# A change to a kernel

A Trainium2 kernel in Tile. Each change is traced through the code before it is run; then its result is given, and at the end why.

## The inputs

From the reference program:

~~~python
D_MODEL = 1024
BATCH = 1
SEQ = 256
DEPTH = 2
CHUNK = 64
EPS = 1e-6
ROPE_BASE = 10000.0
RET_HEADS = 4
RET_DIM = 128
RET_VDIM = 128
ATT_HEADS = 8
ATT_DIM = 64
ATT_LEFT_CHUNKS = 8
REL_CLIP = 128
REL_SIZE = CHUNK - 1 + REL_CLIP + 1
SB_HEADS = 16
SB_DIM = 64
SB_BLOCK = 128
N_EXPERTS = 16
N_GROUPS = 4
TOP_K = 2
D_EXPERT = 512
N_EVEN = (DEPTH + 1) // 2
N_ODD = DEPTH // 2
RET_W = RET_HEADS * RET_DIM
RET_VW = RET_HEADS * RET_VDIM
ATT_W = ATT_HEADS * ATT_DIM
EVEN_IN = 2 * RET_W + 2 * RET_VW + 3 * ATT_W
EVEN_MIX = RET_VW + ATT_W
EVEN_SPLITS = (RET_W, 2 * RET_W, 2 * RET_W + RET_VW, 2 * RET_W + 2 * RET_VW,
               2 * RET_W + 2 * RET_VW + ATT_W, 2 * RET_W + 2 * RET_VW + 2 * ATT_W)
SB_W = SB_HEADS * SB_DIM
ODD_IN = 3 * SB_W
HEAD_DIM = 64
ROPE_DIM = HEAD_DIM // 4
ROPE_THETA = 500000.0
Q_BLOCK = 128
FOX_HEADS = D_MODEL // (2 * HEAD_DIM)
NSA_HEADS = D_MODEL // (2 * HEAD_DIM)
NSA_KV_GROUPS = 2
NSA_HPG = NSA_HEADS // NSA_KV_GROUPS
def setup_inputs(seed=0):
    out = dict(first_inputs(seed))
    for name, value in second_inputs(seed + 1).items():
        if name != "x":
            out[name + "_2"] = value
    return out
def setup_inputs(seed=0):
    import zlib
    import numpy as np
    out = dict(_drawn_inputs(seed))
    spreads = {}
    factors = {'att_q_norm_g': 8.0,
     'att_k_norm_g': 3.837,
     'ev_cmp_pos_k_2': 29.431,
     'ev_cmp_pos_v_2': 4.089,
     'od_lambda_2': 8.0,
     'od_subln_g_2': 64.0,
     'att_rel_bias': 3.241}
    for name, (base, spread) in spreads.items():
        noise = np.random.default_rng([zlib.crc32(name.encode()), seed]).standard_normal(out[name].shape)
        drawn = base * np.exp(spread * noise) if base else spread * noise
        out[name] = __import__('jax').numpy.asarray(drawn.astype(out[name].dtype))
    for name, factor in factors.items():
        out[name] = (out[name] * factor).astype(out[name].dtype)
    return out
~~~

## The kernel

This version passes the check below. Parts that the changes do not touch are left out, as marked.

~~~python
import math
from collections import deque
from contextlib import ExitStack, contextmanager
import numpy as np
import concourse.bass as bass
import concourse.tile as tile
from concourse import mybir
from concourse._compat import with_exitstack
F32 = mybir.dt.float32
F32R = mybir.dt.float32r
BF16 = mybir.dt.bfloat16
I32 = mybir.dt.int32
# ... lines 13 to 16 left out
DRAM = bass.MemoryType.DRAM
P = 128
D = 1024
S = 256
# ... lines 21 to 29 left out
FIRST = 2
# ... lines 31 to 34 left out
NE = 16
# ... lines 36 to 46 left out
def _pack(parts):
# ... lines 48 to 55 left out
    return np.ascontiguousarray(np.concatenate(cols, axis=1)), offs
def shape_constants():
    i = np.arange(P)
    r, q = i[:, None], i[None, :]
    qpos = i[:, None] + 128 * np.arange(2)[None, :]
    cmpm = np.where(16 * np.arange(16)[None, None, :] + 31 <= qpos[:, :, None], 0.0, NEG)
    cmpm[:, :, 15] = NEG
    inv2 = (500000.0 ** (-np.arange(0, 16, 2, dtype=np.float64) / 16)).astype(np.float32)
    keep, ko = _pack([
        ("ident", np.eye(P)),
        ("inv2", np.tile(inv2[None, :], (P, 1))),
        ("ones", np.ones((P, P))),
        ("before", np.tile(np.concatenate([np.arange(4)[None, :] > np.arange(4)[:, None],
                                           np.arange(4)[None, :] < np.arange(4)[:, None]], axis=1).reshape(1, 32), (P, 1))),
# ... lines 70 to 76 stand in the diff
    ])
    masks, _ = _pack([
        ("causal", np.where(q <= r, 0.0, NEG)),
        ("stick", np.where(r < q, 0.0, NEG)),
        ("chunk", np.where(q // 64 <= r // 64, 0.0, NEG)),
        ("lexc", r < q),
    ])
    sums, _ = _pack([
        ("nlinc", -1.0 * (r <= q)),
        ("nones", -np.ones((P, P))),
        ("nuinc", -1.0 * (r >= q)),
    ])
    t = np.arange(S)
    ret = np.zeros((P, 4, 256))
# ... lines 91 to 99 left out
    idx = np.clip(255 - u, -63, 128) + 63
    hot = (np.arange(192)[:, None] == idx[None, :]).astype(np.float32)
# ... lines 102 to 108 left out
class Net:
    def __init__(self, ctx, tc, I, C, ko, fo):
        self.tc, self.nc, self.I, self.C = tc, tc.nc, I, C
# ... lines 112 to 114 left out
        self.gp = en(tc.tile_pool(name="gp", bufs=1))
        self.ring = en(tc.tile_pool(name="ring", bufs=RING))
        self.hl = en(tc.tile_pool(name="hl", bufs=HL))
        self.sp = en(tc.tile_pool(name="sp", bufs=2))
        self.htp = en(tc.tile_pool(name="ht", bufs=1))
        self.turn, self.nload = [self.ring] * RING, 0
        self.ps = en(tc.tile_pool(name="ps", bufs=8, space=PSUM))
        self.dram = en(tc.tile_pool(name="dram", bufs=1, space=DRAM))
# ... lines 123 to 127 left out
    def shared(self, name):
        with self.tc.tile_pool(name=name, bufs=SHARED, reuse_waits="tile") as self.xr:
# ... lines 130 to 151 left out
    def bank(self, shape, name="bk", dt=F32):
        t = self.ps.tile([P, 512], dt, tag="bk", name=name)
        n = int(np.prod(shape[1:]))
        v = t[:, :n]
        if len(shape) == 3:
            v = v.rearrange("p (a b) -> p a b", a=shape[1])
        elif len(shape) == 4:
            v = v.rearrange("p (a b c) -> p a b c", a=shape[1], b=shape[2])
        return v[: shape[0]]
# ... lines 161 to 164 left out
        ps = self.bank([P, 4, P], name="warm")
# ... lines 166 to 169 left out
    def copy(self, out, in_):
        self.flip ^= 1
        if self.flip:
            self.nc.scalar.copy(out, in_)
        else:
            self.nc.vector.tensor_copy(out, in_)
    def split(self, src, hi, lo):
        self.nc.scalar.copy(hi, src)
        self.nc.vector.tensor_tensor(lo, src, hi.bitcast(F32), op=ALU.subtract)
    def load(self, src):
        if len(src.shape) == 4:
            raw = self.slot([P, src.shape[2], src.shape[3]])
            for g in range(2):
                self.nc.sync.dma_start(raw[64 * g:64 * g + 64], src[g])
            return raw
        return self.fetch(self.slot([P, src.shape[0] // P, src.shape[1]]), src)
    def slot(self, shape):
# ... lines 187 to 194 stand in the diff
        a, b = src.shape[1:]
        w = self.hl.tile([P, 2, a, b], F32R, tag="w", name="hl")
        pin(self.nc.scalar.copy(w[:, 0], src))
        pin(self.nc.vector.tensor_tensor(w[:, 1], src, w[:, 0].bitcast(F32), op=ALU.subtract))
# ... lines 199 to 203 left out
    def plan_rows(self, W, ks=None):
# ... lines 205 to 214 left out
    def plan_out(self, W, order=None, halves=()):
# ... lines 216 to 225 left out
    def plan_ffn(self, l):
        def raw(w, f):
# ... lines 228 to 230 left out
            sl = (slice(None), slice(b, b + 1)) if w == "ffn_wd_2" else \
# ... lines 232 to 244 left out
        I = self.I
# ... lines 246 to 288 left out
    def split_ahead(self, n):
        if self.hold:
            n = 1 if n > AHEAD else self.pre
        while len(self.split_units) < n and self.stream and self.stream[0] is not None \
                and (self.live < HL or not self.split_units):
            W, key, src, sl = self.stream.popleft()
# ... lines 295 to 298 left out
    def prefetch(self, n):
        for e in list(self.stream)[:n]:
            if e is None:
                return
            W, key, src, sl = e
# ... lines 304 to 323 left out
    def mm3(self, out, lt, rt, start, stop, pinned=False):
        (lh, ll), (rh, rl) = lt, rt
        mm = self.nc.tensor.matmul
        pin = self.tc.keep_in_program_order if pinned else lambda i: i
        pin(mm(out, lh, rh, start=start, stop=False))
        pin(mm(out, lh, rl, start=False, stop=False))
        pin(mm(out, ll, rh, start=False, stop=stop))
# ... lines 331 to 345 left out
    def step(self, w):
# ... lines 347 to 381 left out
    def lin_rows(self, hT, W, evac):
# ... lines 383 to 386 left out
        for t in range(2):
            ps = self.bank([P, n], name="lin")
            for k0 in range(0, nk, ku):
# ... lines 390 to 392 left out
                for k in range(k0, k0 + ku):
                    sl = (slice(None), k, slice(128 * t, 128 * t + 128))
# ... lines 395 to 421 left out
    def mean_square(self, src, t, out=None):
# ... lines 423 to 436 left out
        ps = self.bank([P, 4, P], name="tr")
# ... lines 438 to 440 left out
    def norm_cols(self, ps, hT, t, k0, A=None, B=None, both=False):
        nc = self.nc
        V, Sc = nc.vector, nc.scalar
        sl = (slice(None), slice(k0, k0 + 4), slice(128 * t, 128 * t + 128))
# ... lines 445 to 450 left out
            f = self.sp.tile([P, 4, P], F32, tag="e1", name="hTf")
# ... lines 452 to 463 left out
        f = self.sp.tile([P, 4, P], F32, tag="e1", name="hTf")
# ... lines 465 to 473 left out
        V.tensor_tensor(lo, f, hi.bitcast(F32), op=ALU.subtract)
    def norm_tile(self, src, ts, xn, tx, hT, t, A=None, B=None):
# ... lines 476 to 479 left out
    def norm_T(self, src, A, B=None, hT=None):
        xn = self.sp.tile([P, 2, D], F32, tag="xn", name="xn", bufs=1)
        hT = hT or self.hT_tiles()
# ... lines 483 to 495 left out
    def norm_raw(self, ap, A, hT=None, after=None, warm=0):
        rs = ap.tile([P, 2], F32, name="rs")
        hT = hT or self.hT_tiles()
# ... lines 499 to 513 left out
        ps = self.bank([P, S], name="rsb")
# ... lines 515 to 518 left out
        self.nc.scalar.activation(R, ps, AF.Copy, scale=scale)
# ... lines 520 to 526 left out
    def rows_T(self, rows, oT, k0, n, t, scale=None):
# ... lines 528 to 530 left out
        ps = self.bank([P, n, P], name="trr")
        for k in range(n):
            self.tr(ps[:, k, :], rows[:, 128 * k:128 * k + 128])
        sl = (slice(None), slice(k0, k0 + n), slice(128 * t, 128 * t + 128))
# ... lines 535 to 543 left out
        nc, I = self.nc, self.I
# ... lines 545 to 551 left out
        self.tok = self.gp.tile([P, 2], BF16, name="tok")
# ... lines 553 to 562 left out
        cc = self.sp.tile([8, P], F32, tag="gt", name="cc")
# ... lines 564 to 570 left out
        I = self.I
        v = self.sp.tile([P, P], F32, tag="e2", name="v1")
# ... lines 573 to 577 left out
        ps = self.bank([P, P], name="vt")
# ... lines 579 to 581 left out
        nc, I = self.nc, self.I
# ... lines 583 to 588 left out
        nc.vector.tensor_copy(self.tok, self.k("tok"))
# ... lines 590 to 609 left out
        mk = self.sp.tile([P, 4 * P], F32, tag="e2", name="mk")
# ... lines 611 to 618 left out
        self.modc, self.moda, self.gate = [], [], {}
# ... lines 620 to 633 left out
        nc, I = self.nc, self.I
        for l, w, half in [self.ada_todo.popleft() for _ in range(n)]:
            if w in (2, 5) and half == 0:
                self.gate[l, w] = self.sp.tile([P, D], F32, tag="gate", name="gate")
# ... lines 638 to 640 left out
                row = self.sp.tile([P, 512], F32, tag="gt", name="adarow")
# ... lines 642 to 656 left out
                row = self.sp.tile([P, 512], F32, tag="gt", name="adarow")
# ... lines 658 to 687 left out
    def out_start(self, oT, W, ks, parts, order=None):
# ... lines 689 to 735 left out
                tmp = self.sp.tile([P, 512], F32, tag="gt" if t else "e2", name="gt2")
# ... lines 737 to 741 left out
    def post_norm(self, ps, t, gbc, rs=None, out=None):
# ... lines 743 to 750 left out
            tmp.append(self.sp.tile([P, 512], F32, tag="e2", name="gt2"))
# ... lines 752 to 764 left out
        g = self.sp.tile([P, D], F32, tag="gate", name="gain")
# ... lines 766 to 770 left out
    def add_mask(self, ps, mask, stop=True):
# ... lines 772 to 774 left out
        pin = self.tc.keep_in_program_order
        ps = [self.bank([P, 384], name="sc") for _ in qk]
# ... lines 777 to 780 left out
    def att_rows(self, ap, ps, more=None, mask=None, scale=1.0, tag=""):
# ... lines 782 to 792 left out
        for t, sl in ((0, slice(0, 128)), (1, slice(128, 384))):
# ... lines 794 to 796 left out
    def p_T(self, ap, p, bufs=2):
        ps = self.bank([P, 384], name="pT")
# ... lines 799 to 805 left out
        mm = self.nc.tensor.matmul
# ... lines 807 to 809 left out
    def weights_rows(self, ap, ps, more=None, mask=None, gate=None):
        V = self.nc.vector
# ... lines 812 to 815 left out
        for t, cs in ((0, slice(0, 128)), (1, slice(128, 384))):
# ... lines 817 to 826 left out
    def rel_setup(self, ap):
        nc, I = self.nc, self.I
        hot = self.sp.tile([96, 2, 384], F32, tag="xn", name="hot", bufs=1)
# ... lines 830 to 833 left out
        pt = self.bank([96, 2, 8], name="rbT")
        for a in range(2):
            self.tr(pt[:, a, :], rb[:, 96 * a:96 * a + 96])
        rbT = self.sp.tile([96, 2, 8], F32, tag="gt", name="rbT")
# ... lines 838 to 841 left out
        ext = self.sp.tile([8, 384], F32, tag="gt", name="rbE")
# ... lines 843 to 845 left out
    def mixer0(self):
        nc, I = self.nc, self.I
        W = I["even_w_in"][0]
        fo = self.fo
        with self.phase("m0") as ap:
            oT = ap.tile([P, KD, S], F32R, name="oTh"), ap.tile([P, KD, S], F32R, name="oTl")
            ft = self.room()[:, 0:self.C["first"].shape[1]]
# ... lines 853 to 859 left out
            xn = self.sp.tile([P, 2, D], F32, tag="xn", name="xn", bufs=1)
# ... lines 861 to 891 left out
                    t1 = self.sp.tile([P, 4, 2, 64], F32, tag="e1", name="e1")
                    t2 = self.sp.tile([P, 4, 2, 64], F32, tag="e2", name="e2")
# ... lines 894 to 909 left out
                    sq = self.sp.tile([P, 512], F32, tag="e1", name="e1")
                    nc.scalar.activation(sq, ps, AF.Square)
                    ss = self.sp.tile([P, 8], F32, tag="ss8", name="ss8")
# ... lines 913 to 916 left out
                    qn = self.sp.tile([P, 8, 64], F32, tag="e2", name="e2")
# ... lines 918 to 930 left out
            def begun():
                ps = {}
                def half(c, k0, units, done):
                    for t in range(2):
                        if (c, t) not in ps:
                            ps[c, t] = self.bank([P, 512], name="lin")
                        for j in range(2):
                            wh, wl = units[j]
                            for k in range(2):
                                kk = k0 + 2 * j + k
                                sl = (slice(None), kk, slice(128 * t, 128 * t + 128))
# ... lines 942 to 978 left out
            def ret_out(h):
                sl = slice(128 * h, 128 * h + 128)
# ... lines 981 to 984 left out
                sq = self.sp.tile([P, 512], F32, tag="e1", name="e1")
# ... lines 986 to 989 left out
                g = self.sp.tile([P, 4, 128], F32, tag="e2", name="e2")
# ... lines 991 to 1034 left out
        V = nc.vector
# ... lines 1036 to 1040 left out
        ps = self.bank([P, 4, 4], name="abp")
# ... lines 1042 to 1047 left out
        rwa = self.sp.tile([P, KD, NE], F32, tag="gt", name="rwa")
        self.rwp = self.sp.tile([P, KD, 2, NE], F32R, tag="e1", name="rwp")
        V.tensor_tensor(rwa, self.rw, A.unsqueeze(2).to_broadcast([P, KD, NE]), op=ALU.mult)
        hi, lo = self.rwp[:, :, 0, :], self.rwp[:, :, 1, :]
        self.tc.keep_in_program_order(nc.scalar.copy(hi, rwa))
        V.tensor_tensor(lo, rwa, hi.bitcast(F32), op=ALU.subtract)
        rwb = self.sp.tile([P, KD, NE], F32, tag="gt", name="rwb")
        V.tensor_tensor(rwb, self.rw, B.unsqueeze(2).to_broadcast([P, KD, NE]), op=ALU.mult)
# ... lines 1056 to 1059 left out
    def moe(self, l):
        nc, I, tc = self.nc, self.I, self.tc
        V = nc.vector
        mm = nc.tensor.matmul
        A, B = self.scale_shift(l, 1)
        with self.phase(f"moe{l}", MOE_RING, True) as mp:
# ... lines 1066 to 1068 left out
            pin = tc.keep_in_program_order
            rbias = self.rbias
            gate = self.gate[l, 5]
            slots = self.k("slots")
            kept = self.sp.tile([P, 4, 256], F32R, tag="gate", name="kept")
            xn = self.sp.tile([P, 2, D], F32, tag="xn", name="xn", bufs=1)
# ... lines 1075 to 1082 stand in the diff
                for k in range(KD):
                    for i in range(2):
                        mm(ps, rwp[:, k, :, :].rearrange("p a e -> p (a e)"), hT[i][:, k, 128 * t:128 * t + 128],
                           start=k + i == 0, stop=k + i == KD)
                lg[t] = self.sp.tile([2 * NE, P], F32, tag="gt", name="lg")
                nc.scalar.copy(lg[t], ps)
            def scored(t):
                pl = self.bank([P, NE], name="rlT")
                mm(pl, lg[t], self.fold, start=True, stop=True)
                V.scalar_tensor_tensor(sc[:, t, :], pl, rs[t], rb, op0=ALU.mult, op1=ALU.add)
            def parts(t):
                for c in range(2):
                    sl = (slice(None), t, slice(512 * c, 512 * c + 512))
                    hi, lo = (e[sl].rearrange("p (k q) -> p k q", k=4) for e in (xh, xl))
# ... lines 1097 to 1107 stand in the diff
                self.warm(WARM[t])
            for t in range(2):
                scored(t)
# ... lines 1111 to 1117 stand in the diff
                c = self.sp.tile([P, n, 4, 8], F32, tag="gt", name=nm + "c")
                own = val.unsqueeze(3).to_broadcast([P, n, 4, 4])
                other = val.unsqueeze(2).to_broadcast([P, n, 4, 4])
                V.tensor_tensor(c[:, :, :, 0:4], other, own, op=ALU.is_gt)
                V.tensor_tensor(c[:, :, :, 4:8], other, own, op=ALU.is_ge)
                m = self.k("before").rearrange("p (a b) -> p a b", a=4).unsqueeze(1).to_broadcast([P, n, 4, 8])
                V.tensor_tensor(c, c, m, op=ALU.mult)
                r = mp.tile([P, n, 4], F32, name=nm + "r")
                V.tensor_reduce(r, c, axis=AX.X, op=ALU.add)
                return r
            sel4 = sel.rearrange("p t (g e) -> p (t g) e", e=4)
            pair = mp.tile([P, 8, 6], F32, name="pair")
# ... lines 1130 to 1146 left out
            rk = mp.tile([P, 2, 16], F32, name="rk")
# ... lines 1148 to 1152 left out
            cnt = mp.tile([1, 8], F32, name="cnt")
            V.tensor_reduce(cnt, pc.rearrange("p (a b) -> p a b", b=2), axis=AX.X, op=ALU.max)
            V.tensor_scalar(cnt[:, 0:FIRST], cnt[:, 0:FIRST], 32.0, None, op0=ALU.add)
            V.tensor_reduce(cnt[:, 0:1], cnt, axis=AX.X, op=ALU.max)
            cnti = mp.tile([1, 8], I32, name="cnti")
            V.tensor_copy(cnti, cnt)
            cs = mp.tile([P, 2, 16], F32, name="cs")
            V.tensor_tensor(cs, sc, pick, op=ALU.mult)
            den = mp.tile([P, 2], F32, name="den")
            V.tensor_reduce(den, cs, axis=AX.X, op=ALU.add)
            V.reciprocal(den, den)
            V.tensor_tensor(cs, cs, den.unsqueeze(2).to_broadcast([P, 2, 16]), op=ALU.mult)
# ... lines 1165 to 1183 stand in the diff
                for b0 in range(k0, k1, 2):
                    ph = self.bank([P, 2, 256], name="ph")
                    for b in range(2):
                        for i, (t, xx) in enumerate(((0, xh), (0, xl), (1, xh), (1, xl))):
                            pin(mm(ph[:, b, :], xx[:, t, 128 * (b0 + b):128 * (b0 + b) + 128], oneh[t],
                                   start=i == 0, stop=i == 3))
                    for b in range(2):
                        k = b0 + b
# ... lines 1192 to 1231 stand in the diff
                        o = out[:, 4:8, :]
                        V.tensor_tensor(o, pt, self.ab[:, 0, b, :].unsqueeze(2).to_broadcast([P, 4, n]), op=ALU.mult)
                        V.tensor_tensor(o, o, self.ab[:, 1, b, :].unsqueeze(2).to_broadcast([P, 4, n]), op=ALU.add)
                        continue
# ... lines 1236 to 1263 stand in the diff
                pg = self.bank([P, 512], name="pg")
                pu = self.bank([P, 512], name="pu")
                for w, pp in ((W[0], pg), (W[1], pu)):
                    for k in range(KD):
                        if p == 0 and w is W[0] and k == 4:
                            gather(4, 8)
                        for j in range(2):
                            pin(mm(pp[64 * j:64 * j + 64, :], hg[0][:, p % 2, k, 64 * j:64 * j + 64], w[j][k // 4][:, k % 4, :],
                                   start=k == 0, stop=k == KD - 1, tile_position=(0, 64 * j)))
                if between:
                    between()
                if p == 0:
                    indices()
# ... lines 1277 to 1300 stand in the diff
                V.tensor_copy(out, pt)
            def scatter(py, t, c, Sm, eh, el):
                mm(py, Sm, eh, start=True, stop=False)
                mm(py, Sm, el, start=False, stop=True)
                xs = self.x[:, t, 512 * c:512 * c + 512]
                V.tensor_tensor(xs, xs, py, op=ALU.add)
            def down(W, hidT, Sm, ws, last=False):
                eo = self.htp.tile([P, 4, 512], F32R, tag="hThi", name="eo")
                po = [self.bank([P, 512], name="po") for c in range(2)]
                for k0 in (0, 2):
                    for c in range(2):
                        for k in range(k0, k0 + 2):
                            for j in range(2):
                                pin(mm(po[c][64 * j:64 * j + 64, :], hidT[:, k, 64 * j:64 * j + 64],
# ... lines 1315 to 1321 left out
                for c in range(2):
                    cs = slice(512 * c, 512 * c + 512)
                    of = self.sp.tile([P, 512], F32, tag="gt", name="of")
                    V.scalar_tensor_tensor(of, po[c], ws, gate[:, cs], op0=ALU.mult, op1=ALU.mult)
                    if last and c:
                        back(1)
                    nc.scalar.copy(eh[c], of)
                    lo = V.tensor_tensor(el[c], of, eh[c].bitcast(F32), op=ALU.subtract)
                    if last:
                        pin(lo)
                    if last and c == 0:
                        self.table("natural_log_exp_and_others")
                self.pending = back
                if last:
                    back(3)
# ... lines 1337 to 1355 stand in the diff
                src = hd.rearrange("p (b q k) -> p b k q", b=2, k=2)
                for k in range(4):
                    self.tr(pt[:, k, :], src[:, k // 2, k % 2, :])
                nc.scalar.activation(hidT, pt[:, :, 0:64], AF.Silu)
                V.tensor_tensor(hidT, hidT, pt[:, :, 64:128], op=ALU.mult)
                return Sm, ws
            def more_down(W, hidT, Sm, ws):
                po = self.bank([P, 512], name="po")
                for k in range(4):
                    for i in range(4):
                        j, c = i % 2, i // 2
                        mm(po[32 * i:32 * i + 32, :], hidT[:, k, 32 * j:32 * j + 32],
                           W[2][j][k // 2][:, k % 2, 512 * c:512 * c + 512], start=k == 0, stop=k == 3,
                           tile_position=(0, 32 * i))
                of = self.sp.tile([P, 512], F32, tag="gt", name="of")
                for c in range(2):
                    h = slice(64 * c, 64 * c + 64)
                    V.scalar_tensor_tensor(of[h, :], po[h, :], ws[h, :], gate[h, 512 * c:512 * c + 512], op0=ALU.mult,
                                           op1=ALU.mult)
                eh, el = (self.sp.tile([P, 512], F32R, tag="e1", name="eoa") for i in range(2))
                self.split(of, eh, el)
                for c in range(2):
                    h = slice(64 * c, 64 * c + 64)
# ... lines 1379 to 1443 stand in the diff
                if p < FIRST:
                    down(W, *up(p, W))
                    continue
                count = nc.values_load(cnti[0:1, p:p + 1], min_val=0, max_val=S, engines=engines)
# ... lines 1448 to 1454 stand in the diff
    def mixer1(self):
        nc, I = self.nc, self.I
        W = I["odd_w_in"][0]
        V, Sc = nc.vector, nc.scalar
        mm = nc.tensor.matmul
        with self.phase("m1", 1) as ap:
            oT = ap.tile([P, KD, S], F32R, name="oTh"), ap.tile([P, KD, S], F32R, name="oTl")
# ... lines 1462 to 1473 left out
            us = self.sp.tile([P, 5, 384], F32R, tag="xn", name="us", bufs=1)
# ... lines 1475 to 1491 left out
                    u = self.sp.tile([P, 384], F32, tag="e1", name="u")
# ... lines 1493 to 1518 left out
            pin = self.tc.keep_in_program_order
            first = self.sp.tile([P, 2, P], F32, tag="e2", name="sums")
# ... lines 1521 to 1535 left out
    def rope_setup(self):
        nc = self.nc
        V = nc.vector
        with self.tc.tile_pool(name="rp", bufs=1) as rp:
# ... lines 1540 to 1570 left out
        V, G = self.nc.vector, self.nc.gpsimd
        cos, sin = (a[:, t, :].unsqueeze(1).to_broadcast([P, nh, 8]) for a in self.trig)
        x1, x2 = view[:, :, 0:8], view[:, :, 8:16]
        a = self.sp.tile([P, 4, nh, 8], F32, tag="e2", name="rope")
# ... lines 1575 to 1580 left out
    def mixer2(self):
        nc, I = self.nc, self.I
        V, Sc, G = nc.vector, nc.scalar, nc.gpsimd
        mm = nc.tensor.matmul
        W = I["ev_w_in_2"][0]
        with self.phase("m2") as ap:
# ... lines 1587 to 1607 left out
            def rows(c0, n, more=None):
                def evac(t, ps):
                    self.scaled(R[:, t, c0 - 1536:c0 - 1536 + n], ps, rs[:, t:t + 1])
                    if more is not None:
                        more(t)
                return self.lin_rows(hT, W[:, c0:c0 + n], evac)
# ... lines 1614 to 1637 left out
                qs = self.sp.tile([P, 4, 2, 64], F32, tag="gt", name="qs")
# ... lines 1639 to 1653 left out
            def forget():
# ... lines 1655 to 1664 left out
                pg = self.bank([72, S], name="fall")
# ... lines 1666 to 1671 left out
            def compressed():
# ... lines 1673 to 1683 left out
                for i, (nm, c0) in enumerate((("k", 520), ("v", 648))):
                    px = self.bank([P, 2, 2, 64], name="cx")
# ... lines 1686 to 2013 left out
            def rows(t, hT):
                units.extend(self.unit(W) for W in (wg, wg, wu, wu) if t == 0)
                pairs.append(self.bank([P, 2, 256], name="pr"))
                for j in range(2):
                    for i in range(2):
                        wh, wl = units[2 * i + j]
                        for k in range(4):
                            sl = (slice(None), 4 * j + k, slice(128 * t, 128 * t + 128))
                            self.mm3(pairs[t][:, i, :], (hT[0][sl], hT[1][sl]), (wh[:, k, :], wl[:, k, :]),
                                     i + j + k == 0, i + j == 2 and k == 3)
                        if t:
                            self.free()
# ... lines 2026 to 2046 left out
            def up(f):
                pp = [self.bank([P, 2, 256], name="pgu") for _ in range(2)]
                for i, W in enumerate((wg, wu)):
                    wh, wl = self.unit(W)
                    for k in range(KD):
                        mm(pp[i], wh[:, k, :], both[:, :, k, :], start=k == 0, stop=False)
                        mm(pp[i][:, 0, :], wl[:, k, :], hi[:, k, :], start=False, stop=k == KD - 1)
                    self.free()
                g, u = (ap.tile([P, 256], F32, tag=n, name=n, bufs=3) for n in "gu")
                if not rsb:
                    rsb.append(self.spread(ap, rs))
                for i, e in enumerate((g, u)):
                    Sc.copy(e, pp[i][:, 1, :])
                    V.tensor_tensor(e, pp[i][:, 0, :], e, op=ALU.add)
                    if i == 0:
                        V.tensor_tensor(g, g, rsb[0], op=ALU.mult)
                        Sc.activation(g, g, AF.Silu)
                V.tensor_tensor(g, g, u, op=ALU.mult)
                gh = ap.tile([P, 256], F32R, tag="gh", name="gh", bufs=6)
                gl = ap.tile([P, 256], F32R, tag="gl", name="gl", bufs=6)
                self.split(g, gh, gl)
                act[f] = gh, gl
# ... lines 2069 to 2151 left out
def kernel(**inputs):
# ... lines 2153 to 2161 left out
    C = {}
    for name, a in consts.items():
        arrays[f"const_{name}"] = a
        C[name] = nc.dram_tensor(f"const_{name}", a.shape, F32, kind="ExternalInput").ap()
# ... lines 2166 to 2170 left out
~~~

## The check

Each version is built for the chip and then run in the instruction-level simulator with its race detector on. The run must end, and the outputs must be finite and agree with the reference within bounds. A version can fail by a data race, a semaphore race, a deadlock, NaN or inf, wrong values, a read of memory that it has not written, or a refusal by the build. The simulator fills memory that was never written with NaN and refuses most reads of bytes that still belong to an earlier tile. Tile gives a tile its slot at its first write; tiles of one tag take their slots in the order in which the code first writes them, while other ready work may be reordered; a deadlock over slots is found when the kernel is built. The race detector takes semaphore waits and drains, with what follows from them, as order. Queue order serves between TensorE's matmuls and transposes, except in the row-tile case below; on another engine it does not order a compute instruction's write after an earlier compute instruction's read, whatever the distance. It also counts as data races, when nothing orders them, two engines on one PSUM bank and 32-partition quadrant, reads included; two matmuls from different row tiles of one tiling mode into one bank and quadrant; and two Pool instructions in which different Q7 cores both read or both write the same 16 partitions, the cores being counted from each operand's start partition. A wait on an engine's compute instruction covers its earlier compute instructions. Most reads of SBUF or PSUM bytes last written under another tensor's name are refused, padding included.

## Change 1, to the kernel above

~~~diff
--- before.py
+++ after.py
@@ -70,7 +70,7 @@
         ("selfox", np.arange(72)[:, None] % 64 == np.arange(8)[None, :]),
         ("head16", i[:, None] // 16 == np.arange(8)[None, :]),
         ("sum32", i[:, None] % 32 == np.arange(32)[None, :]),
-        ("tok", i[:, None] + 128 * np.arange(2)[None, :]),
+        ("tok", 1 + i[:, None] + 128 * np.arange(2)[None, :]),
         ("slots", np.tile(np.arange(1, 257), (P, 1))),
         ("cmpm", cmpm.reshape(P, 32)),
         ("even", np.concatenate([r == 2 * np.arange(64)[None, :], r == 2 * np.arange(64)[None, :] + 1], axis=1)),
@@ -187,8 +187,8 @@
         pool = self.turn[self.nload % len(self.turn)]
         self.nload += 1
         return pool.tile(shape, F32, tag="hTlo" if pool is self.htp else "w", name="w")
-    def fetch(self, raw, src, rows="(k p) n -> p k n"):
-        self.nc.sync.dma_start(raw, src.rearrange(rows, p=P))
+    def fetch(self, raw, src, rows="(k p) n -> p k n", by=None):
+        (by or self.nc.sync).dma_start(raw, src.rearrange(rows, p=P))
         return raw
     def wsplit(self, src):
         pin = self.tc.keep_in_program_order
@@ -1075,8 +1075,7 @@
             hT = self.hT_tiles()
             rwp, rb = self.rwp, self.rb
             sc = mp.tile([P, 2, 16], F32, name="sc")
-            xh = mp.tile([P, 2, D], F32R, name="xh")
-            xl = mp.tile([P, 2, D], F32R, name="xl")
+            xh, xl = (mp.tile([P, 2, D + NE], F32R, tag=n, name=n)[:, :, 0:D] for n in ("xh", "xl"))
             lg, rs = {}, {}
             def logits(t):
                 ps = self.bank([2 * NE, P], name="rl")
@@ -1097,11 +1096,12 @@
                     src = xn[sl].rearrange("p (q k) -> p k q", k=4)
                     pin(nc.scalar.copy(hi, src))
                     pin(nc.gpsimd.tensor_tensor(lo, src, hi.bitcast(F32), op=ALU.subtract))
+            xd = self.dram.tile([S, D + NE], F32, name="xd")
             for t in range(2):
                 for k0 in (0, 4):
                     self.norm_cols(self.norm_turn(self.x, t, k0), hT, t, k0)
                 rs[t] = self.norm_rows(self.x, t, xn, t)
-            xd = self.dram.tile([S, D], F32, name="xd")
+                pin(nc.gpsimd.dma_start(xd[128 * t:128 * t + 128, 0:D], xn[:, t, :]))
             parts(0)
             for t in range(2):
                 logits(t)
@@ -1111,7 +1111,6 @@
             self.warm(WARM[2])
             nc.scalar.activation(sc, sc, AF.Sigmoid)
             parts(1)
-            nc.gpsimd.dma_start(xd.rearrange("(t p) d -> p t d", p=P), xn)
             sel = mp.tile([P, 2, 16], F32, name="sel")
             V.tensor_tensor(sel, sc, rbias.unsqueeze(1).to_broadcast([P, 2, 16]), op=ALU.add)
             def rank(val, n, nm):
@@ -1165,19 +1164,17 @@
             ch = mp.tile([P, 2, 16], F32R, name="ch")
             cl = mp.tile([P, 2, 16], F32R, name="cl")
             self.split(cs, ch, cl)
+            nc.gpsimd.dma_start(xd[:, D:].rearrange("(t p) e -> p t e", p=P), cs)
             def hot(ps, c0, n):
                 m, ohs = 2 * len(ps), []
                 io = slots[:, c0:c0 + n].unsqueeze(1).to_broadcast([P, m, n])
                 for t in range(2):
-                    if m == 4:
-                        oh = kept[:, t, :].rearrange("p (e s) -> p e s", e=m)
-                    else:
-                        oh = mp.tile([P, m, n], F32R, tag=f"oh{m}{t}", name="oh")
+                    oh = kept[:, t, :].rearrange("p (e s) -> p e s", e=m)
                     e = rk[:, t, 2 * ps[0]:2 * ps[0] + m].unsqueeze(2).to_broadcast([P, m, n])
                     V.tensor_tensor(oh, e, io, op=ALU.is_equal)
                     ohs.append(oh.rearrange("p e s -> p (e s)"))
                 return ohs
-            hg = []
+            hg, own_places = [], []
             def gather(k0, k1):
                 if not hg:
                     hg.append(self.sp.tile([P, 2, KD, P], F32, tag="xn", name="hg", bufs=1))
@@ -1192,40 +1189,45 @@
                         nc.scalar.activation(hg[0][:, :, k, :], ph[:, b, :].rearrange("p (a c) -> p a c", a=2), AF.Identity,
                                              scale=self.ab[:, 0, k // 4, k % 4:k % 4 + 1],
                                              bias=self.ab[:, 1, k // 4, k % 4:k % 4 + 1])
-            ones_of, idx, got = [], mp.tile([P, 16], I32, name="idx"), []
+            oneh, ones_of, idx, got = [], [], mp.tile([P, 14], I32, name="idx"), []
+            number = mp.tile([P, 14], F32, name="number")
             def tokens_of():
                 for h in range(2):
                     for t in range(2):
-                        o = self.sp.tile([P, 3, 192], BF16, tag=("e2", "gt")[h], name="ohb")
+                        o = self.sp.tile([P, 3, 256], BF16, tag=("e2", "gt")[h], name="ohb")
                         e = rk[:, t, 4 + 6 * h:10 + 6 * h].rearrange("p (q j) -> p q j", j=2).unsqueeze(3)
-                        for c, n, s0 in ((0, 64, 0), (128, 32, 64)):
+                        for c, n, s0 in ((0, 64, 0), (128, 32, 64), (192, 32, 64)):
                             V.tensor_tensor(o[:, :, c:c + 2 * n].rearrange("p q (j s) -> p q j s", j=2),
                                             e.to_broadcast([P, 3, 2, n]),
                                             slots[:, s0:s0 + n].unsqueeze(1).unsqueeze(1).to_broadcast([P, 3, 2, n]),
                                             op=ALU.is_equal)
                         ones_of.append(o)
             def indices():
-                px = self.bank([P, 16], name="px")
+                px = self.bank([P, 14], name="px")
                 for p in range(2, 8):
                     h, q = (p - 2) // 3, (p - 2) % 3
-                    for c, n, col in ((0, 128, p), (128, 64, 8 + p)):
+                    for c, col in ((0, p), (128, 6 + p)):
                         for t in range(2):
-                            mm(px[0:n, col:col + 1], ones_of[2 * h + t][:, q, c:c + n], self.tok[:, t:t + 1],
+                            mm(px[:, col:col + 1], ones_of[2 * h + t][:, q, c:c + 128], self.tok[:, t:t + 1],
                                start=t == 0, stop=t == 1)
-                V.tensor_copy(idx[:, 2:8], px[:, 2:8])
-                V.tensor_copy(idx[0:64, 10:16], px[0:64, 10:16])
-                got.extend(mp.tile([P, 2, D], F32, tag=n, name=n) for n in ("xh", "xl"))
+                none = mp.tile([P, 14], F32, name="none")
+                V.tensor_copy(number[:, 2:], px[:, 2:])
+                V.tensor_scalar(none[:, 2:], number[:, 2:], 0.5, 2.0 * S, op0=ALU.is_lt, op1=ALU.mult)
+                V.scalar_tensor_tensor(idx[:, 2:], number[:, 2:], -1.0, none[:, 2:], op0=ALU.add, op1=ALU.add)
+                for n in ("xh", "xl"):
+                    got.append(mp.tile([P, 2, D + NE], F32, tag=n, name=n))
+                    V.memset(got[-1][:, :, D:], 0.0)
                 rows(0, 2)
                 rows(0, 3)
                 rows(1, 2)
             def rows(i, p):
-                n = 64 if i else 128
-                nc.gpsimd.indirect_dma_start(got[i][0:n, p % 2, :], None, xd[:, :],
-                                             bass.IndirectOffsetOnAxis(ap=idx[0:n, 8 * i + p:8 * i + p + 1], axis=0))
-            def columns(src, n, out):
+                nc.gpsimd.indirect_dma_start(got[i][:, p % 2, :], None, xd[:, :],
+                                             bass.IndirectOffsetOnAxis(ap=idx[:, 6 * i + p:6 * i + p + 1], axis=0),
+                                             bounds_check=S - 1, oob_is_err=False)
+            def columns(src, n, out, banks=None):
                 src = src.rearrange("r (b q k) -> r b k q", b=2, k=4)
                 for b in range(2):
-                    pt = self.bank([P, 4, n], name="hgT")
+                    pt = banks[b].rearrange("p (k n) -> p k n", k=4) if banks else self.bank([P, 4, n], name="hgT")
                     for k in range(4):
                         self.tr(pt[:, k, :], src[:, b, k, :])
                     if b:
@@ -1236,28 +1238,31 @@
                     for k in range(4):
                         nc.scalar.activation(out[:, k, :], pt[:, k, :], AF.Identity, scale=self.ab[:, 0, b, k:k + 1],
                                              bias=self.ab[:, 1, b, k:k + 1])
-            def places(oh, p, r):
+            def places(oh, p):
                 pS = self.bank([P, 256], name="pS")
                 pw = self.bank([P, 16], name="pw")
                 for t in range(2):
                     self.tr(pS[:, 128 * t:128 * t + 128], oh[t].bitcast(F32))
                     mm(pw, oh[t], ch[:, t, :], start=t == 0, stop=False)
                     mm(pw, oh[t], cl[:, t, :], start=False, stop=t == 1)
-                Sm = kept[:, 3 if r else 2, :]
-                if not r:
-                    ws = mp.tile([P, 1], F32, tag="ws", name="ws", bufs=3)
-                else:
-                    ws = mp.tile([P, 1], F32, tag="wsa", name="wsa")
+                Sm = kept[:, 2, :]
+                ws = mp.tile([P, 1], F32, tag="ws", name="ws", bufs=3)
                 nc.scalar.copy(Sm, pS)
-                m = 32 if r else 64
-                for i in range(P // m):
-                    e = 2 * p + i % 2
-                    nc.scalar.copy(ws[m * i:m * i + m, :], pw[m * i:m * i + m, e:e + 1])
+                for j in range(2):
+                    h = slice(64 * j, 64 * j + 64)
+                    nc.scalar.copy(ws[h, :], pw[h, 2 * p + j:2 * p + j + 1])
+                return Sm, ws
+            def known(p, i, Sm):
+                V.tensor_scalar(Sm, slots, number[:, 6 * i + p:6 * i + p + 1], None, op0=ALU.is_equal)
+                ws = mp.tile([P, 1], F32, tag=("ws", "wsa")[i], name="ws", bufs=(3, 1)[i])
+                m = 32 if i else 64
+                for g in range(P // m):
+                    h, e = slice(m * g, m * g + m), D + 2 * p + g % 2
+                    nc.scalar.copy(ws[h, :], got[i][h, p % 2, e:e + 1])
                 return Sm, ws
             def up(p, W, between=None):
-                nonlocal oneh
                 if p == 0:
-                    oneh = hot((0, 1), 0, 64)
+                    oneh.extend(hot((0, 1), 0, 64))
                     gather(0, 4)
                     tokens_of()
                 q = slice(128 * (p % 2), 128 * (p % 2) + 128)
@@ -1277,24 +1282,23 @@
                 if self.pending:
                     self.pending(2)
                 hd = self.sp.tile([P, 512], F32, tag="e1", name="hd")
-                nc.scalar.activation(hd, pg, AF.Silu)
-                V.tensor_tensor(hd, hd, pu, op=ALU.mult)
+                pin(nc.scalar.activation(hd, pg, AF.Silu))
+                pin(V.tensor_tensor(hd, hd, pu, op=ALU.mult))
                 hidT = self.sp.tile([P, 4, P], F32, tag="e2", name="hidT")
                 turn_hidden(hd, hidT)
                 if self.pending:
                     self.pending(2)
-                Sm, ws = places([oneh[t][:, q] for t in range(2)], p, 0)
+                Sm, ws = places([oneh[t][:, q] for t in range(2)], p) if p < FIRST else own_places.pop(0)
                 if 1 <= p < 7:
-                    columns(got[0][:, (p + 1) % 2, :], P, hg[0][:, (p + 1) % 2])
+                    columns(got[0][:, (p + 1) % 2, 0:D], P, hg[0][:, (p + 1) % 2])
+                    own_places.append(known(p + 1, 0, kept[:, p % 2, :]))
                     if p < 6:
                         rows(1, p + 2)
                     if p < 5:
                         rows(0, p + 3)
-                if p in (1, 3, 5):
-                    oneh = hot((p + 1, p + 2), 0, 64)
                 return hidT, Sm, ws
-            def turn_hidden(hd, out):
-                pt = self.bank([P, 4, P], name="hT")
+            def turn_hidden(hd, out, bank=None):
+                pt = bank.rearrange("p (k n) -> p k n", k=4) if bank is not None else self.bank([P, 4, P], name="hT")
                 src = hd.rearrange("p (b q k) -> p b k q", b=2, k=2)
                 for k in range(4):
                     self.tr(pt[:, k, :], src[:, k // 2, k % 2, :])
@@ -1337,19 +1341,15 @@
                     if l:
                         self.split_ahead(PRE)
             def more_up(p, W, hidT):
-                oh = hot((p,), 64, 32)
                 hga = self.sp.tile([P, KD, 64], F32, tag="e1", name="hga")
-                columns(got[1][0:64, p % 2, :], 64, hga)
+                columns(got[1][0:64, p % 2, 0:D], 64, hga)
                 pp = self.bank([P, 512], name="pgu")
                 for k in range(KD):
                     for i in range(4):
                         c, j = i // 2, i % 2
                         mm(pp[32 * i:32 * i + 32, :], hga[:, k, 32 * j:32 * j + 32], W[c][j][k // 4][:, k % 4, :],
                            start=k == 0, stop=k == KD - 1, tile_position=(0, 32 * i))
-                twice = self.sp.tile([P, 2, 2, 64], F32R, tag="gt", name="ohd")
-                for t in range(2):
-                    V.tensor_copy(twice[:, t], oh[t].unsqueeze(1).to_broadcast([P, 2, 64]))
-                Sm, ws = places([twice[:, t].rearrange("p c s -> p (c s)") for t in range(2)], p, 1)
+                Sm, ws = known(p, 1, kept[:, 3, :])
                 hd = self.sp.tile([P, 512], F32, tag="gt", name="hda")
                 nc.scalar.copy(hd, pp)
                 pt = self.bank([P, 4, P], name="hT")
@@ -1379,65 +1379,60 @@
                     for t in range(2):
                         scatter(self.bank([P, 512], name="py"), t, c, Sm[h, 128 * t:128 * t + 128], eh[h, :], el[h, :])
             engines = (mybir.EngineType.PE, mybir.EngineType.DVE, mybir.EngineType.Activation)
-            def weights(src, step, p, into=None):
+            def weights(src, step, p):
                 w = I[src][l, 2 * p], I[src][l, 2 * p + 1]
                 n = w[0].shape[1]
-                into = [t.rearrange("p (k n) -> p k n", n=n) for t in into or [self.slot([P, 2048]) for i in range(4)]]
+                into = [self.slot([P, 2048]).rearrange("p (k n) -> p k n", n=n) for i in range(4)]
                 cut = [(j, k0) for k0 in range(0, w[0].shape[0], step) for j in range(2)]
                 t = [self.fetch(raw, w[j][k0:k0 + step, :], "(p k) n -> p k n") for raw, (j, k0) in zip(into, cut)]
                 return t[0::2], t[1::2]
             def first_two(p):
                 return [weights("exp_w_gate", 512, p), weights("exp_w_up", 512, p)]
-            def rest():
-                W.extend(first_two(6))
-                self.spare = [self.slot([P, 2048]) for i in range(4)]
-                left = nc.values_load(cnti[0:1, 0:1], min_val=0, max_val=2 * S, engines=engines + (mybir.EngineType.SP,))
+            def rest(p, t):
+                left = nc.values_load(cnti[0:1, 0:1], min_val=0, max_val=2 * S,
+                                      engines=engines + (mybir.EngineType.Pool,))
                 with tc.If(left > 96):
+                    wv = mp.tile([P, 16], F32, tag="wv", name="wv")
+                    space = [e.rearrange("p a d -> p (a d)")[:, 0:2048] for e in got]
+                    hc = hg[0][:, (p + 1) % 2]
+                    hid = self.sp.tile([P, 4, P], F32, tag="e1", name="hide")
+                    banks = [self.bank([P, 512], name="be") for i in range(6)]
+                    V.tensor_scalar(wv[:, 0:2 * FIRST], rk[:, t, 0:2 * FIRST], 64.0, None, op0=ALU.is_gt)
+                    V.tensor_scalar(wv[:, 2 * FIRST:], rk[:, t, 2 * FIRST:], 96.0, None, op0=ALU.is_gt)
+                    V.tensor_tensor(wv, wv, cs[:, t, :], op=ALU.mult)
+                    nc.gpsimd.dma_start(space[0][:, 0:D], xd[128 * t:128 * t + 128, 0:D])
+                    columns(space[0][:, 0:D], P, hc, banks[0:2])
                     n = 0
-                    wv = mp.tile([P, 16], F32, name="wv")
-                    ft = self.spare[0][:, 0:1024]
-                    hc = self.spare[0][:, 1024:2048].rearrange("p (k n) -> p k n", n=P)
-                    hid = self.spare[0][:, 0:512].rearrange("p (k n) -> p k n", n=P)
-                    for t in range(2):
-                        V.tensor_scalar(wv[:, 0:2 * FIRST], rk[:, t, 0:2 * FIRST], 64.0, None, op0=ALU.is_gt)
-                        V.tensor_scalar(wv[:, 2 * FIRST:], rk[:, t, 2 * FIRST:], 96.0, None, op0=ALU.is_gt)
-                        V.tensor_tensor(wv, wv, cs[:, t, :], op=ALU.mult)
-                        nc.sync.dma_start(ft, xd[128 * t:128 * t + 128, :])
-                        columns(ft, P, hc)
-                        for e in range(NE):
-                            ps = []
-                            for src in ("exp_w_gate", "exp_w_up"):
-                                ps.append(self.bank([P, 512], name="pe"))
-                                for b in range(2):
-                                    w = self.spare[1 + n % 3].rearrange("p (k n) -> p k n", n=512)
-                                    n += 1
-                                    self.fetch(w, I[src][l, e][512 * b:512 * b + 512, :], "(p k) n -> p k n")
-                                    for k in range(4):
-                                        mm(ps[-1], hc[:, 4 * b + k, :], w[:, k, :], start=b + k == 0, stop=b + k == 4)
-                            hd = self.sp.tile([P, 512], F32, tag="gt", name="hde")
-                            nc.scalar.activation(hd, ps[0], AF.Silu)
-                            V.tensor_tensor(hd, hd, ps[1], op=ALU.mult)
-                            turn_hidden(hd, hid)
-                            po = [self.bank([P, 512], name="poe") for c in range(2)]
+                    def fetched(src, nd):
+                        nonlocal n
+                        n += 1
+                        return self.fetch(space[n % 2].rearrange("p (k n) -> p k n", n=nd), src, "(p k) n -> p k n", nc.gpsimd)
+                    for e in range(NE):
+                        for i, src in enumerate(("exp_w_gate", "exp_w_up")):
                             for b in range(2):
-                                w = self.spare[1 + n % 3].rearrange("p (k n) -> p k n", n=D)
-                                n += 1
-                                self.fetch(w, I["exp_w_down"][l, e][256 * b:256 * b + 256, :], "(p k) n -> p k n")
-                                for k in range(2):
-                                    for c in range(2):
-                                        mm(po[c], hid[:, 2 * b + k, :], w[:, k, 512 * c:512 * c + 512], start=b + k == 0,
-                                           stop=b + k == 2)
-                            for c in range(2):
-                                sl = slice(512 * c, 512 * c + 512)
-                                of = self.sp.tile([P, 512], F32, tag="gt", name="ofe")
-                                V.scalar_tensor_tensor(of, po[c], wv[:, e:e + 1], gate[:, sl], op0=ALU.mult, op1=ALU.mult)
-                                V.tensor_tensor(self.x[:, t, sl], self.x[:, t, sl], of, op=ALU.add)
-            oneh, W = None, []
+                                w = fetched(I[src][l, e][512 * b:512 * b + 512, :], 512)
+                                for k in range(4):
+                                    mm(banks[2 + i], hc[:, 4 * b + k, :], w[:, k, :], start=b + k == 0, stop=b + k == 4)
+                        hd = self.sp.tile([P, 512], F32, tag="gt", name="hde")
+                        nc.scalar.activation(hd, banks[2], AF.Silu)
+                        V.tensor_tensor(hd, hd, banks[3], op=ALU.mult)
+                        turn_hidden(hd, hid, banks[0])
+                        for b in range(2):
+                            w = fetched(I["exp_w_down"][l, e][256 * b:256 * b + 256, :], D)
+                            for k in range(2):
+                                for c in range(2):
+                                    mm(banks[4 + c], hid[:, 2 * b + k, :], w[:, k, 512 * c:512 * c + 512], start=b + k == 0,
+                                       stop=b + k == 2)
+                        for c in range(2):
+                            sl = slice(512 * c, 512 * c + 512)
+                            of = self.sp.tile([P, 512], F32, tag="gt", name="ofe")
+                            V.scalar_tensor_tensor(of, banks[4 + c], wv[:, e:e + 1], gate[:, sl], op0=ALU.mult, op1=ALU.mult)
+                            V.tensor_tensor(self.x[:, t, sl], self.x[:, t, sl], of, op=ALU.add)
+                    for i, q in ((0, p + 1), (1, p + 1), (0, p + 2)):
+                        if q < 8:
+                            rows(i, q)
             for p in range(8):
-                if p != 6:
-                    W = first_two(p)
-                    self.spare = None
-                W = W[-2:] + [weights("exp_w_down", 256, p, self.spare)]
+                W = first_two(p) + [weights("exp_w_down", 256, p)]
                 if p == 7:
                     self.turn, self.nload = [self.ring] * RING, 0
                     self.resume()
@@ -1448,7 +1443,7 @@
                 hidT = self.sp.tile([P, 4, 64], F32, tag="e2", name="hidTb")
                 with tc.If(count > 64):
                     Sm, ws = more_up(p, W, hidT)
-                own = up(p, W, rest if p == 5 else None)
+                own = up(p, W, (lambda: rest(p, p - 5)) if p in (5, 6) else None)
                 with tc.If(count > 64):
                     more_down(W, hidT, Sm, ws)
                 down(W, *own, p == 7)
~~~

### Trace

1. Hunks in order.
- `tok` becomes 1..256, held in BF16 `self.tok`.
- `fetch` gains an issuing engine `by`.
- `xh`, `xl` become `[P, 2, D + NE]` F32R under tags "xh", "xl", viewed at `0:D`.
- `xd` becomes DRAM `[S, D + NE]`; columns `0:D` are written per `t` by pinned GpSimd DMAs, and the old single DMA goes.
- A GpSimd DMA writes `cs` into `xd[:, D:]`.
- `hot` keeps only the `kept` branch; `own_places` and `number [P,14]` are added, and `idx` goes from `[P, 16]` to `[P,14]`.
- `ohb` grows to `[P, 3, 256]`; `px` is `[P, 14]` with 128 output partitions; `none` is added; the `got` tails are memset.
- `rows` gathers 128 rows of 1040 with `bounds_check=S - 1, oob_is_err=False`.
- `columns` and `turn_hidden` take banks; `places` loses `r`; `known` builds `Sm` and `ws`.
- `up` pins two instructions, pops `own_places` and drops the later `hot`; `more_up` calls `known(p, 1, ...)`.
- `rest(p, t)` runs at p = 5 and 6, using `got`, `hg`, a tag "e1" tile `hid`, six banks and Pool DMAs.

2. Are the indices right? `px[:, p]` sums a one-hot times `tok` over both `t`, giving token+1, or 0 for an empty slot. Integers up to 256 are exact in bf16. Columns are p = 2..7 and 6+p = 8..13; `number[:, 2:]` reads exactly those twelve. Each column's group runs start then stop before the next `start`, which clears bits and leaves data. `none` is 512 where `number < 0.5`. So token 17 gives `idx` 17 and an empty slot gives 511. The `ohb` slices 0:128, 128:192 and 192:256 fill all 256 columns; 1536 bytes stays under the 2 KiB tiles of "e2" and "gt". Indices hold.

3. What does an empty slot receive? In the passing code an empty slot summed to 0 and gathered row 0, so every gathered partition was written. Now 511 exceeds `bounds_check=S - 1`, and with `oob_is_err=False` the evident intent is a skipped row; the Trainium skill does not say what the destination then holds. The line `V.memset(got[-1][:, :, D:], 0.0)` shows reliance on skipped rows keeping their bytes. It covers only columns 1024:1040.

4. Do empty slots occur? Top-2 over 256 tokens gives 512 assignments over 16 experts, 32 on average. The main region has 64 slots per expert for experts 4..15, 768 in all, so at least 256 are empty whatever the input.

5. Who writes `got[0][row, p % 2, 0:D]` for a skipped row before its first read? `got[0]` is a new tile of tag "xh" and takes the slot where `parts` wrote `xh[:, t, 0:1024]`. The layouts match: 1040 elements of 4 bytes per half. At p = 1, `columns(got[0][:, 0, 0:D], P, ...)` transposes all 128 partitions. Writers under `got[0]` so far: the memset of `D:` and `rows(0, 2)`, `rows(0, 3)`. An empty partition's 4096 bytes were last written by `nc.scalar.copy(hi, src)` into the earlier tile. Both tiles pass `name="xh"`, but they are two `mp.tile` calls, one F32R and one F32. The check refuses most reads of bytes that still belong to an earlier tile. On the chip those bytes are finite and `Sm` zeroes their contribution. In the simulator the read may be refused, unless it credits the whole destination pattern of the indirect DMA as written. The suspicion stays open and is met at p = 1 of the first `moe`.

6. The same question for `got[1]`: `columns(got[1][0:64, p % 2, 0:D], 64, hga)` runs only under `count > 64`, and then reads the overflow slots, mostly empty. Same exposure, conditional and later.

7. Is `xd` complete and ordered before the gathers? Rows 0:128 and 128:256 of `0:D` come from `xn[:, t, :]` after `norm_rows`; `xd[:, D:]` comes from `cs`, as 256 runs of 64 bytes. The three writes are disjoint and cover all 1040 columns. The gather reads `xd[:, :]` of a pool tile, so Tile waits on their completion. `hg` takes the single "xn" slot only after both DMAs have read `xn`. Both sides are F32, so no cast arises.

8. Slices of `kept`. `hot((0, 1), 0, 64)` writes `kept[:, 0]` and `kept[:, 1]`. At p = 0 `places` writes `kept[:, 2]`, read by `down(0)`. At p = 1 `places` reads both one-hots, then `known(2, 0, kept[:, 1, :])` overwrites the second; that is write after read on a tracked tile, and `gather` finished at p = 0. At p = 2 the pop returns slice 1 and `known(3)` writes slice 0. At p = 3 `known(4)` writes slice 1 again; `down(2)` defers its scatter through `self.pending`, and `up(3)` calls `self.pending(2)` twice before `known`. The body of `back` is left out. With two `c` and two `t`, four scatters match those two calls. At p = 6 `known(7)` writes slice 0, and p = 7 pops it.

9. Values in `known`. `Sm[slot, s] = (slots[s] == number[slot])` compares 1..256 with token+1, the transposed one-hot; an empty slot gives a zero row. `ws` reads column `D + 2p + g % 2`: partitions 0:64 take expert 2p and 64:128 take 2p+1. For `i = 1` the 32-row groups alternate 2p, 2p+1, matching the duplicated `ohb` columns. Those bytes are written under `got` by the memset. A stale weight from two trips earlier is finite and meets a zero row. Tag "ws" has three buffers, with at most the tiles for p−1, p and p+1 alive.

10. Slots in `rest`. It is called between the matmuls into `pg`, `pu` and their readers, so two banks are held. Six more make 8, equal to `bufs=8`, provided the `po` banks of the previous `down` are evacuated; the printed `scalar_tensor_tensor(of, po[c], ...)` does so before. On "e1", `hid` lives inside the block, `hga` ended in `more_up`, and `hd` follows. Two pins are added after the block; their partners in program order are partly in lines left out. No cycle follows from the printed lines.

11. Data in `rest`, taken only when `left > 96`. At p = 5 `hc = hg[0][:, 0]` is free until `columns` refills it for p = 6. The overwritten `got` halves are restored by `rows(0, 6)`, `rows(1, 6)`, `rows(0, 7)`; at p = 6 by `rows(0, 7)`, `rows(1, 7)`. `space` spans flat columns 0:2048 and so overwrites the tail at 1024:1040 with finite weights, which again meet zero rows. `got[1]` for the current p was consumed in `more_up` already.

12. Space. `xh` and `xl` grow by 128 bytes each; the `oh2t` tiles go. The total cannot be formed.

13. Weighing. Index arithmetic, `kept` rotation, `xd` ordering and the bank count close. A build-time slot or pin cycle around `rest` is possible but not shown. The read in step 5 happens on every schedule: empty partitions of `got[0][:, 0, 0:D]` have no writer under the new tile, and the memset stops at the 16 tail columns. The check says "most reads", and this takes the transposes in `columns` to be among them. It passes only if a skipped row counts as written. The forecast is a refused read of an earlier tile's bytes at the first `columns` call on `got[0]`.

Verdict before the run: it reads memory that it has not written, or goes out of bounds (chance of passing: 40 in 100).

### Result

The version passed the check. It also gave the right result on a Trainium2 chip.

## Why change 1 passed

A near version read memory that it had not written, or went out of bounds:

~~~text
RuntimeError: Attempt to read data for psum tensor px_2025 (id: 118) accessed memory that's potentially conflicting with
  - warm_1795 (line 153, id: 103)
  - pc_1877 (line 153, id: 110)
~~~

From that version to this one:

~~~diff
--- before.py
+++ after.py
@@ -1190,6 +1190,6 @@
                                              scale=self.ab[:, 0, k // 4, k % 4:k % 4 + 1],
                                              bias=self.ab[:, 1, k // 4, k % 4:k % 4 + 1])
-            oneh, ones_of, idx, got = [], [], mp.tile([P, 16], I32, name="idx"), []
-            number = mp.tile([P, 16], F32, name="number")
+            oneh, ones_of, idx, got = [], [], mp.tile([P, 14], I32, name="idx"), []
+            number = mp.tile([P, 14], F32, name="number")
             def tokens_of():
                 for h in range(2):
@@ -1204,12 +1204,12 @@
                         ones_of.append(o)
             def indices():
-                px = self.bank([P, 16], name="px")
+                px = self.bank([P, 14], name="px")
                 for p in range(2, 8):
                     h, q = (p - 2) // 3, (p - 2) % 3
-                    for c, col in ((0, p), (128, 8 + p)):
+                    for c, col in ((0, p), (128, 6 + p)):
                         for t in range(2):
                             mm(px[:, col:col + 1], ones_of[2 * h + t][:, q, c:c + 128], self.tok[:, t:t + 1],
                                start=t == 0, stop=t == 1)
-                none = self.sp.tile([P, 16], F32, tag="ss8", name="none")
+                none = mp.tile([P, 14], F32, name="none")
                 V.tensor_copy(number[:, 2:], px[:, 2:])
                 V.tensor_scalar(none[:, 2:], number[:, 2:], 0.5, 2.0 * S, op0=ALU.is_lt, op1=ALU.mult)
@@ -1223,5 +1223,5 @@
             def rows(i, p):
                 nc.gpsimd.indirect_dma_start(got[i][:, p % 2, :], None, xd[:, :],
-                                             bass.IndirectOffsetOnAxis(ap=idx[:, 8 * i + p:8 * i + p + 1], axis=0),
+                                             bass.IndirectOffsetOnAxis(ap=idx[:, 6 * i + p:6 * i + p + 1], axis=0),
                                              bounds_check=S - 1, oob_is_err=False)
             def columns(src, n, out, banks=None):
@@ -1254,5 +1254,5 @@
                 return Sm, ws
             def known(p, i, Sm):
-                V.tensor_scalar(Sm, slots, number[:, 8 * i + p:8 * i + p + 1], None, op0=ALU.is_equal)
+                V.tensor_scalar(Sm, slots, number[:, 6 * i + p:6 * i + p + 1], None, op0=ALU.is_equal)
                 ws = mp.tile([P, 1], F32, tag=("ws", "wsa")[i], name="ws", bufs=(3, 1)[i])
                 m = 32 if i else 64
~~~

The read most open to refusal is `V.tensor_copy(number[:, 2:], px[:, 2:])`, which takes every column of a PSUM tile from 2 upward. The rule is the check's: most reads of bytes still belonging to an earlier tile are refused. With `px = self.bank([P, 14], name="px")` and `for c, col in ((0, p), (128, 6 + p))`, p = 2..7 writes columns 2..7 and 8..13 on 128 partitions, exactly the twelve read.

The near version had `[P, 16]` and `8 + p`: columns 2..7 and 10..15 were written, 8 and 9 never. The message names `px_2025` against `warm_1795` and `pc_1877`, likely earlier owners of that bank; it gives no column. The kernel before the change had the same gap but copied `px[:, 2:8]` and `px[0:64, 10:16]` separately. On a chip (not run) the near version's two stale columns would likely have gone unused, since `8 * i + p` never gives 8 or 9.

The other exposure is empty slots: index 511 against `bounds_check=S - 1, oob_is_err=False`. The read of `got[0][:, (p + 1) % 2, 0:D]` was accepted. Finite leftovers meet a zero row of `Sm`, because `number` is 0 and `slots` runs from 1 to 256.

The trace in hindsight. Step 13 went wrong by forecasting the refusal left open in step 5: "It passes only if a skipped row counts as written. The forecast is a refused read". Step 3 had left open what the destination holds, so the verdict rested on an unchecked assumption about how the simulator books an out-of-range row. The printed `rows` names `got[i][:, p % 2, :]`, all 128 partitions and 1040 columns, as a destination under the new tile, issued before `columns`; that favoured leaving the point open. The pass shows the read accepted, not the mechanism. Step 6 falls with it wherever that branch ran.

Step 2 closed the real risk ("reads exactly those twelve"), and its example holds: token 17, counted from 0 as the rows of `xd` are, gives `number` 18 and `idx` 17. Step 4's 256 is the bound; with experts 0..3 taking tokens, more slots are empty.

To carry over. When index columns in a PSUM tile are renumbered and then read with one open slice such as `px[:, 2:]`, list the columns the matmuls write and match them against the slice. A gather with `oob_is_err=False` whose destination spans the whole region later read is no certain refusal: here the check accepted that read.
